# A change to a kernel

A Trainium2 kernel in raw Bass. Each change is traced through the code before it is run; then its result is given, and at the end why.

## The inputs

From the reference program:

~~~python
D_MODEL = 1024
BATCH = 1
SEQ = 256
DEPTH = 1
RET_HEADS = 4
RET_QK_DIM = 128
RET_V_DIM = 256
RET_CHUNK = 128
RET_QK_W = RET_HEADS * RET_QK_DIM
RET_V_W = RET_HEADS * RET_V_DIM
NA_HEADS = 8
NA_HEAD_DIM = 64
NA_W = NA_HEADS * NA_HEAD_DIM
GRID_W = 64
NA_WIN_ROWS = 8
NA_WIN_COLS = 16
NA_Q_BLOCK_COLS = 16
NA_K_BLOCK_COLS = 32
NA_REL_ROWS = 2 * NA_WIN_ROWS - 1
NA_REL_COLS = 2 * NA_WIN_COLS - 1
D_FF = 2816
RMS_EPS = 1e-6
ROPE_BASE = 10000.0
NEG_INF = -1e30
MIX_SPLITS = (RET_QK_W, RET_QK_W, RET_V_W, RET_V_W, NA_W, NA_W, NA_W, D_MODEL, D_MODEL)
MIX_IN_W = sum(MIX_SPLITS)
DEPTH_2 = 2
N_MIXERS = 2
N_A = (DEPTH_2 + 1) // 2
N_B = DEPTH_2 // 2
WIDTH = 3 * D_MODEL // 2
LRU_HEADS = 12
LRU_BLOCK = WIDTH // LRU_HEADS
CONV_A = 4
CONV_B = 3
LRU_C = 8.0
NORM_EPS = 1e-6
_drawn_inputs = setup_inputs
def setup_inputs(seed=0):
    out = dict(first_inputs(seed))
    for name, value in second_inputs(seed + 1).items():
        if name != "x":
            out[name + "_2"] = value
    return out
def setup_inputs(seed=0):
    import zlib
    import numpy as np
    out = dict(_drawn_inputs(seed))
    spreads = {}
    factors = {'na_rel_bias': 8.0,
     'ffn2_post_norm': 3.031,
     'norm_g_2': 3.491,
     'a_conv_b_2': 3.123,
     'a_gate_b_2': 8.0,
     'final_g_2': 2.836}
    for name, (base, spread) in spreads.items():
        noise = np.random.default_rng([zlib.crc32(name.encode()), seed]).standard_normal(out[name].shape)
        drawn = base * np.exp(spread * noise) if base else spread * noise
        out[name] = __import__('jax').numpy.asarray(drawn.astype(out[name].dtype))
    for name, factor in factors.items():
        out[name] = (out[name] * factor).astype(out[name].dtype)
    return out
~~~

## The kernel

This version passes the check below. Parts that the changes do not touch are left out, as marked.

~~~python
from contextlib import ExitStack
import numpy as np
import concourse.bass as bass
from concourse import mybir
F32 = mybir.dt.float32
F32R = mybir.dt.float32r
ALU = mybir.AluOpType
ACT = mybir.ActivationFunctionType
P = 128
S = 256
T = S // P
DM = 1024
# ... lines 13 to 16 left out
RH, RQ, RV = 4, 128, 256
NH, ND = 8, 64
GW, GR = 64, S // 64
WIN = 16
QB, KB = 16, 32
NB = GW // QB
KEY0 = [min(max(b * QB - WIN // 2, 0), GW - KB) for b in range(NB)]
KINDS = [0, 1, 1, 2]
UNITS = NH // 2 * NB
FIRST_UNIT = 7
REL_R, REL_C = 15, 31
EPS = 1e-6
BIG = 1e30
UNIT = 512
GROUP = 4 * UNIT
RING = 6
STAGES = [("f1_in", 22), ("f1_out", 11), ("mix_in", 26), ("na_out", 2), ("ret_out", 4), ("mix_out", 4),
# ... lines 34 to 36 left out
GROUPS = dict(STAGES)
ACC_READERS = {"f1_in": "V" * 2, "f1_out": "V", "mix_in": "AVVVVVVVVAAAA", "na_out": "V", "mix_out": "V",
               "f2_in": "V" * 2, "f2_out": "V", "a_in": "AA", "a_out": "V", "b_in": "V" * 2, "b_out": "V"}
ACC_ORDER = "".join(ACC_READERS.values())
FIRST_ACC = {}
for _name in ACC_READERS:
    FIRST_ACC[_name] = sum(len(v) for k, v in ACC_READERS.items() if k in FIRST_ACC)
FILL_COUNTS = [("f1_in", 2), ("t1", 4), ("rq", 2), ("rk", 2), ("rs", 4), ("rp", 4),
# ... lines 45 to 51 stand in the diff
STRAIGHT, CHUNKS = 4, 18
CHUNKS_BEFORE = {"f1_in": 0, "f2_in": CHUNKS}
A_STRAIGHT, A_PAIRS = 4, 8
B_STRAIGHT, B_PAIRS = 4, 20
RELEASE = []
for _name, _n in STAGES:
    for _g in range(_n):
        if _name in CHUNKS_BEFORE and _g >= STRAIGHT:
# ... lines 60 to 75 left out
NEXT_GROUP = [FIRST_GROUP[name] for name in ("f1_in", "mix_in", "f2_in", "a_in", "b_in")] + [NG]
# ... lines 77 to 83 left out
def build(nc, first_in, weights, x_turned_in, x_in, gain0_in, gains, rot_in, colmask_in, dist_in, decay_in, lam_in, bias_in, gate_w_in,
          gate_b_in, conv_a_in, conv_ab_in, conv_b_in, out):
    with ExitStack() as ctx:
        base = nc.sbuf_base + (-nc.sbuf_base) % 32
        cursor = [base]
        def at(name, shape, dt, offset):
            return nc.alloc_sbuf_tensor_at(name, shape, dt, offset=offset)
# ... lines 91 to 96 left out
        def sem(name):
            return ctx.enter_context(nc.semaphore(name))
# ... lines 99 to 115 left out
        logit = sb("logit", [P, 2 * RH + CH])
        ls = [sb(f"ls{i}", [P, 2 * RH + CH]) for i in range(5)]
# ... lines 118 to 129 left out
        ret_sumsq = sb("ret_sumsq", [P, T, RH])
        ret_std = sb("ret_std", [P, T, RH])
        ret_rstd = sb("ret_rstd", [P, T, RH])
# ... lines 133 to 135 left out
        area = cursor[0] + (base - cursor[0]) % 1024
# ... lines 137 to 145 left out
        prod = at("prod", [P, 2, T, 256], F32, area + 47104)
        gate_c = at("gate_c", [P, 2, S], F32, area + 51200)
        prod_c = at("prod_c", [P, 2, S], F32, area + 53248)
        warm = at("warm", [P, P + 256], F32, area + 63488)
        rstd0_diag = at("rstd0_diag", [P, T, P], F32, area + 65536)
        rstd0_row = at("rstd0_row", [P, S], F32, area + 66560)
        nqT = at("nqT", [P, UNITS, P], F32, area)
        nkT = at("nkT", [P, NH // 2, S], F32, area + 8192)
# ... lines 154 to 161 stand in the diff
        ynaT_hi = at("ynaT_hi", [P, NH // 2, S], F32R, area + 12288)
        ynaT_lo = at("ynaT_lo", [P, NH // 2, S], F32R, temp_at + 4096)
        decay = at("decay", [P, RH, T, S], F32, area + 32768)
        decay_lo = at("decay_lo", [P, RH, T, S], F32R, area + 32768)
# ... lines 166 to 172 stand in the diff
        stage = at("stage", [P, T, 512], F32, area + 53248)
        rot_b = at("rot_b", [P, T, 512], F32, area + 57344)
        dist = at("dist", [P, 2, T, S], F32, temp_at + 4096)
        bias_raw = at("bias_raw", [P, 2, GR, KB], F32, area + 61440)
        bias_m = at("bias_m", [P, 2, GR, KB], F32, area + 62464)
        neg_s = at("neg_s", [P, 2, P], F32, area + 63488)
        prob = at("prob", [P, 2, P], F32, temp_at)
        probT = at("probT", [P, 2, P], F32, temp_at + 1024)
# ... lines 181 to 197 left out
        acc = ctx.enter_context(nc.psum_tensor("acc", [P, T, 2, UNIT], F32))
        aux = ctx.enter_context(nc.psum_tensor("aux", [P, 4, UNIT], F32))
# ... lines 200 to 224 left out
        bank_hi = sem("bank_hi")
        bank_free = sem("bank_free")
# ... lines 227 to 256 left out
        rot_done = sem("rot_done")
# ... lines 258 to 264 left out
        nqk_copied = sem("nqk_copied")
# ... lines 266 to 357 left out
        def _(pool):
# ... lines 359 to 372 left out
            for dst, src in ((colmask, colmask_in), (conv_a, conv_a_in), (conv_ab, conv_ab_in),
                             (conv_b, conv_b_in), (gate_b, gate_b_in), (rot, rot_in)):
                pool.dma_start(dst[:], src).then_inc(consts_in, 16)
            pool.dma_start(logit[:, 0:2 * RH], decay_in.partition_broadcast(P)).then_inc(consts_in, 16)
            pool.dma_start(logit[:, 2 * RH:], lam_in).then_inc(consts_in, 16)
# ... lines 378 to 385 left out
            pool.wait_ge(bank_full, FIRST_FILL["t1"] + 4)
# ... lines 387 to 391 left out
            def mask_bias(s):
# ... lines 393 to 397 left out
                g.tensor_tensor(bias_m[:, s % 2], bias_raw[:, s % 2],
                                colmask[:, KINDS[s % NB]].unsqueeze(1).to_broadcast([P, GR, KB]), ALU.add).then_inc(bias_ready, 1)
# ... lines 400 to 403 left out
            for n in range(2 * T):
                t = n % T
                pool.wait_ge(acc_free_dve[t], ACC_ORDER[:FIRST_ACC["mix_in"] + (2, 5)[n // T]].count("V"))
                g.tensor_tensor(stage[:, t], stage[:, t], rot_b[:, t], ALU.add).then_inc(rot_done, 1)
# ... lines 408 to 411 left out
            pool.wait_ge(bank_full, FIRST_FILL["rp"] + RH)
# ... lines 413 to 419 left out
            def input_gates(chunks):
                for ch in chunks:
                    pool.wait_ge(g_taken, ch + 1)
                    step(g.tensor_tensor(ri[:, ch, 1], ri[:, ch, 1], u[:, ch], ALU.mult))
                    g.tensor_tensor(ri[:, ch, 1], ri[:, ch, 1], u[:, ch], ALU.add).then_inc(iu_ready, 1)
# ... lines 425 to 428 left out
        def _(act):
# ... lines 430 to 432 left out
            def round_group(g):
                act.wait_ge(landed[g % RING], 16 * (g // RING + 1))
                a.activation(w_hi[:, g % RING], raw[:, g % RING], ACT.Copy).then_inc(hi_done, 1)
# ... lines 436 to 439 left out
            def take_hi(stage_name, n, dst, bank, source=None, scale=1.0):
                act.wait_ge(bank_full, FIRST_FILL[stage_name] + n + 1)
                a.activation(dst, source if source is not None else aux[:, bank], ACT.Copy, scale=scale)\
                    .then_inc(bank_hi, 1)
            def norm(n, post, factor, stage_name):
# ... lines 445 to 461 left out
                def parts(t):
                    if n == 5:
                        return
                    for h in range(2):
                        take_hi(f"t{n}", 2 * t + h, xT_hi[:, 4 * h:4 * h + 4, t * P:(t + 1) * P], 2 * t + h,
                                source=aux[:, 2 * t + h].rearrange("p (c q) -> p c q", c=4))
# ... lines 468 to 482 left out
            def opening():
# ... lines 484 to 495 left out
                def round_unit(j):
                    act.wait_ge(unit_landed[j], 16)
                    part = slice(j * UNIT, (j + 1) * UNIT)
                    a.activation(w_hi[:, 0, part], raw[:, 0, part], ACT.Copy).then_inc(unit_hi, 1)
# ... lines 500 to 523 left out
            def swiglu(which, normed):
# ... lines 525 to 538 left out
                def hidden_hi(j, par):
                    act.wait_ge(bank_full, f0 + 1 + j)
                    dst = hT_hi[:, bass.ds(2 * j, 2), :] if not isinstance(j, int) else hT_hi[:, 2 * j:2 * j + 2, :]
                    a.activation(dst, aux[:, par].rearrange("p (c q) -> p c q", c=2), ACT.Copy).then_inc(bank_hi, 1)
                c_before = CHUNKS_BEFORE[st]
                def gate_second_part(n):
# ... lines 545 to 547 left out
                    a.activation(gate_c[:, n % 2], acc[:, n % 2, 0, S:2 * S], ACT.Copy).then_inc(gate_part, 1)
                def up_second_part(n):
                    act.wait_ge(chunk_full, c_before + n + 1)
                    a.activation(prod_c[:, n % 2], acc[:, n % 2, 1, S:2 * S], ACT.Copy).then_inc(up_part, 1)
# ... lines 552 to 554 left out
                def chunk_round(n):
                    act.wait_ge(prod_ready, c_before + n + 1)
                    a.activation(hT_hi[:, STRAIGHT + n, :], prod_c[:, n % 2], ACT.Copy).then_inc(chunk_hi, 1)
# ... lines 558 to 570 left out
                if g0 == 0:
                    act.wait_ge(rstd0_row_full, 1)
                    a.activation(rstd0_row[:], aux[:, 2, 0:S], ACT.Copy).then_inc(rstd0_row_ready, 1)
# ... lines 574 to 596 left out
            def pair_hi(p):
                act.wait_ge(o_full, NB * (p + 1))
                if p == 0:
                    act.wait_ge(nv_spread, 16 * NB * GR)
                for e in range(2):
                    i = a.activation(ynaT_hi[64 * e:64 * e + 64, p, :], aux[64 * e:64 * e + 64, 3, e * S:(e + 1) * S],
                                     ACT.Copy)
                i.then_inc(y_hi, 1)
            def ret_squares(h):
                act.wait_ge(bank_full, FIRST_FILL["rp"] + h + 1)
                for t in range(T):
                    i = a.activation(rot_b[:, t, 0:RV], aux[:, 0, t * RV:(t + 1) * RV], ACT.Square,
# ... lines 609 to 614 left out
            for c in range(13):
                for t in range(T):
                    par = c % 2
                    slot = 2 * c + t
                    round_to(g0 + 2 * c + 4 + t)
                    source = acc[:, t, par]
                    act.wait_ge(acc_full[t], c0 + c + 1)
                    if c == 0:
# ... lines 623 to 629 stand in the diff
                    elif c in (7, 8):
                        i = a.activation(y_ret[:, t, (c - 7) * 512:(c - 6) * 512], source, ACT.Tanh, scale=0.5)
                        i.then_inc(gate_ready[t], 1)
                    elif c >= 9:
                        dst, col = (m_ret, c - 9) if c < 11 else (m_na, c - 11)
                        act_frees(t, a.activation(dst[:, t, col * 512:(col + 1) * 512], source, ACT.Tanh, scale=0.5))
                    if 3 <= slot < 3 + RH:
# ... lines 637 to 642 stand in the diff
                    if 0 <= n < UNITS and n % NB == NB - 1:
                        pair_hi(n // NB)
                    if 13 <= slot < 13 + RH:
                        h = slot - 13
                        act.wait_ge(bank_free, FIRST_FILL["rs"] + h + 1)
                        a.activation(decay_hi[h][:], decay[:, h], ACT.Copy).then_inc(decay_hi_done, 1)
                    if 18 <= slot < 22:
                        ret_squares(slot - 18)
# ... lines 651 to 653 left out
                    if slot in (24, 25):
                        tt = slot - 24
                        for h in range(2):
                            bank = h
                            take_hi("yret", 2 * tt + h, yretT_hi[:, 4 * h:4 * h + 4, tt * P:(tt + 1) * P], bank,
                                    source=aux[:, bank].rearrange("p (c q) -> p c q", c=4))
            round_to(FIRST_GROUP["mix_out"] + 1)
            for t in range(T):
                for h in range(2):
                    take_hi("merged", 2 * t + h, xT_hi[:, 4 * h:4 * h + 4, t * P:(t + 1) * P], 2 * t + h,
                            source=aux[:, 2 * t + h].rearrange("p (c q) -> p c q", c=4), scale=0.5)
# ... lines 665 to 671 left out
            def conv_start(f):
# ... lines 673 to 676 left out
                source = aux[:, f % 2] if f < A_STRAIGHT else pair_bank(f - A_STRAIGHT)
                for k in range(2):
                    ch = 2 * f + k
                    a.activation(u[:, ch], source[:, k * S:(k + 1) * S], ACT.Identity,
                                 bias=conv_ab[:, ch:ch + 1], scale=conv_a[:, ch, 3:4]).then_inc(conv_head, 1)
            def gates_of(ch):
                act.wait_ge(g_full, ch + 1)
                for k in range(2):
                    i = a.activation(ri[:, ch, k], aux[:, 2 + ch % 2, k * S:(k + 1) * S],
# ... lines 686 to 693 left out
            def gated_hi(n):
                act.wait_ge(yg_ready, n + 1)
                a.activation(yT_hi[:, 2 * n:2 * n + 2, :], yg[n].rearrange("p (c q) -> p c q", c=2), ACT.Copy)\
                    .then_inc(bank_hi, 1)
# ... lines 698 to 701 left out
            def stage_columns(c, t):
                act.wait_ge(acc_full[t], c0 + c + 1)
                act_frees(t, a.activation(a_stage[c][:, t], acc[:, t, c], ACT.Copy))
# ... lines 705 to 766 left out
            def b_gates(j, par, t):
# ... lines 768 to 770 left out
                a.activation(b_gate[:, t, P:2 * P], acc[:, t, par, 3 * P:4 * P], ACT.Copy).then_inc(gate_ready[t], 1)
            def b_hi(j, par):
                act.wait_ge(b_y_ready, 1 + j)
                dst = yT_hi[:, j, :] if isinstance(j, int) else yT_hi[:, bass.ds(j, 1), :].rearrange("p a q -> p (a q)")
                a.activation(dst, b_y[:, par], ACT.Copy).then_inc(bank_hi, 1)
# ... lines 776 to 824 left out
        def _(dve):
# ... lines 826 to 850 left out
            def take_lo(stage_name, q, dst, hi, source, scale=None):
                dve.wait_ge(bank_hi, FIRST_SPLIT[stage_name] + q + 1)
                if scale is None:
                    i = v.tensor_tensor(dst, source, hi.bitcast(F32), ALU.subtract)
                else:
                    i = v.scalar_tensor_tensor(dst, source, scale, hi.bitcast(F32), ALU.mult, ALU.subtract)
                i.then_inc(bank_free, 1)
            def norm(n, post, factor, stage_name):
                posts = {1: 0, 2: 1, 3: 2}
                after = NEXT_GROUP[n]
                for t in range(T):
# ... lines 862 to 887 left out
                    if n < 5:
                        for h in range(2):
                            cols = slice(t * P, (t + 1) * P)
# ... lines 891 to 957 left out
            def swiglu(which):
# ... lines 959 to 967 left out
                def hidden_lo(j, par):
                    chunks = slice(2 * j, 2 * j + 2) if isinstance(j, int) else bass.ds(2 * j, 2)
                    dve.wait_ge(bank_hi, q0 + 1 + j)
                    v.tensor_tensor(hT_lo[:, chunks, :], aux[:, par].rearrange("p (c q) -> p c q", c=2),
                                    hT_hi[:, chunks, :].bitcast(F32), ALU.subtract).then_inc(bank_free, 1)
                c_before = CHUNKS_BEFORE[st]
                def chunk_gate(n):
                    b = n % 2
                    dve.wait_ge(gate_part, c_before + n + 1)
                    if which == "f1":
                        if n == 0:
                            dve.wait_ge(rstd0_row_ready, 1)
                        step(v.tensor_tensor(gate_c[:, b], acc[:, b, 0, 0:S], gate_c[:, b], ALU.add))
                        v.tensor_tensor(gate_c[:, b], gate_c[:, b], rstd0_row[:], ALU.mult).then_inc(gate_summed, 1)
                    else:
                        v.tensor_tensor(gate_c[:, b], acc[:, b, 0, 0:S], gate_c[:, b], ALU.add).then_inc(gate_summed, 1)
                def chunk_up(n):
                    b = n % 2
                    dve.wait_ge(up_part, c_before + n + 1)
                    v.tensor_tensor(prod_c[:, b], acc[:, b, 1, 0:S], prod_c[:, b], ALU.add).then_inc(up_summed, 1)
# ... lines 988 to 992 left out
                def chunk_low(n):
                    dve.wait_ge(chunk_hi, c_before + n + 1)
                    v.tensor_tensor(hT_lo[:, STRAIGHT + n, :], prod_c[:, n % 2], hT_hi[:, STRAIGHT + n, :].bitcast(F32),
                                    ALU.subtract).then_inc(chunk_lo, 1)
# ... lines 997 to 1025 left out
            def copy_fill(name, n, copies):
                dve.wait_ge(bank_full, FIRST_FILL[name] + n + 1)
                for k, (dst, src) in enumerate(copies):
                    i = v.tensor_copy(dst, src)
                i.then_inc(bank_free, 1)
            def heads_of(bank):
                return aux[:, bank].rearrange("p (c q) -> p c q", c=4)
            def rotate(t, par, n):
                source = acc[:, t, par].rearrange("p (h s i) -> p h s i", h=RH, s=2)
                turned = rot_b[:, t].rearrange("p (h s i) -> p h s i", h=RH, s=2)
                v.tensor_tensor(stage[:, t].rearrange("p (a i) -> p a i", a=2 * RH),
                                acc[:, t, par].rearrange("p (a i) -> p a i", a=2 * RH),
                                rot[:, t, 0:1].to_broadcast([P, 2 * RH, 64]), ALU.mult)
                v.tensor_tensor(turned[:, :, 0], source[:, :, 1], rot[:, t, 2:3].to_broadcast([P, RH, 64]), ALU.mult)
                i = v.tensor_tensor(turned[:, :, 1], source[:, :, 0], rot[:, t, 1:2].to_broadcast([P, RH, 64]),
                                    ALU.mult)
                i.then_inc(acc_free_dve[t], 1)
            for c in range(13):
                for t in range(T):
                    par, slot = c % 2, 2 * c + t
                    if 2 <= slot < 2 + RH:
                        dve.wait_ge(dist_in_s, 16)
                        for h in (slot - 2,):
                            step(v.tensor_scalar(decay[:, h], dist[:, 0], log_gamma[:, h:h + 1], None, ALU.mult))
                            v.scalar_tensor_tensor(decay[:, h].rearrange("p a q -> p (a q)"),
                                                   dist[:, 1].rearrange("p a q -> p (a q)"),
                                                   log_gamma[:, RH + h:RH + h + 1],
                                                   decay[:, h].rearrange("p a q -> p (a q)"), ALU.mult, ALU.add)\
# ... lines 1054 to 1064 left out
                    if slot in (3, 8, 9):
                        dve.wait_ge(acc_full[t], c0 + c + 1)
                        if c == 4:
                            dve.wait_ge(bank_full, FIRST_FILL["rq"] + t + 1)
                        rotate(t, par, T * (c // 4) + t)
                    if c == 2:
                        if t == 0:
                            dve.wait_ge(pad_set, 2)
                        for half in range(2):
                            p = 2 * t + half
                            dve.wait_ge(nqk_copied, p + 1)
                            queries = nqT[:, NB * p:NB * (p + 1)].rearrange("p b (e r c) -> p e r b c", e=2, r=GR)
                            for e in range(2):
# ... lines 1078 to 1084 stand in the diff
                        for half in range(2):
# ... lines 1086 to 1092 stand in the diff
                        dve.wait_ge(rv_hi_done, 2 * (c - 5) + t + 1)
                        v.tensor_tensor(rv_lo[:, t, part], acc[:, t, par], rv_hi[:, t, part].bitcast(F32), ALU.subtract)\
                            .then_inc(acc_free_dve[t], 1)
                    if c in (7, 8):
                        dve.wait_ge(gate_ready[t], 2 + c - 6)
                        part = y_ret[:, t, (c - 7) * 512:(c - 6) * 512]
                        v.scalar_tensor_tensor(part, part, 1.0, acc[:, t, par], ALU.add, ALU.mult)\
                            .then_inc(acc_free_dve[t], 1)
                        if c == 8 and t == 1:
# ... lines 1102 to 1109 stand in the diff
                        if s - 1 >= 2:
                            dve.wait_ge(o_full, s - 2)
                        v.tensor_copy(probT[:, (s - 1) % 2], aux[:, 2, 0:P]).then_inc(pT_copied, 1)
                    if 0 <= s < UNITS:
                        dve.wait_ge(s_full, s + 1)
                        dve.wait_ge(bias_ready, s + 1)
                        if s >= 2:
                            dve.wait_ge(p_ready, s - 1)
                        v.tensor_tensor_reduce(out=neg_s[:, s % 2], in0=aux[:, 1, 0:P],
                                               in1=bias_m[:, s % 2].rearrange("p a q -> p (a q)"), scale=-1.0,
                                               scalar=3e38, op0=ALU.add, op1=ALU.min,
                                               accum_out=neg_max[:, s:s + 1]).then_inc(s_reduced, 1)
                    if 12 <= slot < 16:
                        h = slot - 12
                        dve.wait_ge(bank_full, FIRST_FILL["rs"] + h + 1)
                        if h == 0:
                            dve.wait_ge(decay_done, RH)
                        flat = decay[:, h].rearrange("p a q -> p (a q)")
                        v.scalar_tensor_tensor(flat, aux[:, 0], RQ ** -0.5, flat, ALU.mult, ALU.mult)\
                            .then_inc(bank_free, 1)
                    if 14 <= slot < 14 + RH:
                        h = slot - 14
                        dve.wait_ge(decay_hi_done, h + 1)
                        v.tensor_tensor(decay_lo[:, h], decay[:, h], decay_hi[h][:].bitcast(F32), ALU.subtract)\
                            .then_inc(decay_lo_done, 1)
                    if 0 <= s - 2 < UNITS and (s - 2) % NB == NB - 1:
                        p = (s - 2) // NB
                        dve.wait_ge(y_hi, p + 1)
                        for e in range(2):
                            rows, cols = slice(64 * e, 64 * e + 64), slice(e * S, (e + 1) * S)
                            i = v.tensor_tensor(ynaT_lo[rows, p, :], aux[rows, 3, cols],
                                                ynaT_hi[rows, p, :].bitcast(F32), ALU.subtract)
                        i.then_inc(y_taken, 1)
                    if 18 <= slot < 22:
                        h = slot - 18
                        dve.wait_ge(ret_sq, h + 1)
                        for tt in range(T):
                            part = y_ret[:, tt, h * RV:(h + 1) * RV]
                            i = v.tensor_tensor(part, part, aux[:, 0, tt * RV:(tt + 1) * RV], ALU.mult)
                        i.then_inc(bank_free, 1)
                        if h == RH - 1:
                            dve.wait_ge(bank_free, FIRST_FILL["rp"] + RH)
                    if slot == 22:
                        dve.wait_ge(ret_std_s, 1)
                        step(v.reciprocal(ret_rstd[:], ret_std[:]))
                        for tt in range(T):
                            for h in range(RH):
# ... lines 1157 to 1159 left out
                    if slot in (24, 25):
                        tt = slot - 24
                        cols = slice(tt * P, (tt + 1) * P)
                        for h in range(2):
                            chunks = slice(4 * h, 4 * h + 4)
                            take_lo("yret", 2 * tt + h, yretT_lo[:, chunks, cols], yretT_hi[:, chunks, cols],
                                    heads_of(h))
            low_to(FIRST_GROUP["ret_out"] + 4)
            for t in range(T):
                dve.wait_ge(acc_full[t], FIRST_ACC["na_out"] + 1)
                dve.wait_ge(acc_free_act[t], ACC_ORDER[:FIRST_ACC["na_out"]].count("A"))
                v.scalar_tensor_tensor(m_na[:, t], m_na[:, t], 1.0, acc[:, t].rearrange("p h n -> p (h n)"),
                                       ALU.add, ALU.mult).then_inc(acc_free_dve[t], 1)
            for t in range(T):
# ... lines 1174 to 1177 left out
                for h in range(2):
                    part = slice(h * 512, (h + 1) * 512)
                    step(v.scalar_tensor_tensor(m_ret[:, t, part], m_ret[:, t, part], 1.0, aux[:, 2 * t + h],
                                                ALU.add, ALU.mult))
                    v.tensor_tensor(m_ret[:, t, part], m_ret[:, t, part], m_na[:, t, part], ALU.add)\
# ... lines 1183 to 1187 left out
                for h in range(2):
                    cols, chunks = slice(t * P, (t + 1) * P), slice(4 * h, 4 * h + 4)
                    take_lo("merged", 2 * t + h, xT_lo[:, chunks, cols], xT_hi[:, chunks, cols], heads_of(2 * t + h),
# ... lines 1191 to 1195 left out
            def conv_rest(f):
                dve.wait_ge(conv_head, 2 * f + 2)
                source = aux[:, f % 2] if f < A_STRAIGHT else pair_bank(f - A_STRAIGHT)
                for lag in (1, 2, 3):
                    for k in range(2):
                        ch = 2 * f + k
                        i = v.scalar_tensor_tensor(u[:, ch, lag:], source[:, k * S:(k + 1) * S - lag],
                                                   conv_a[:, ch, 3 - lag:4 - lag], u[:, ch, lag:], ALU.mult, ALU.add)
                        if k == 1 and lag < 3:
                            step(i)
                i.then_inc(bank_free if f < A_STRAIGHT else pair_taken, 1)
            def with_rate(m):
                four = slice(4 * m, 4 * m + 4)
                dve.wait_ge(et_ready, 8 * m + 8)
                dve.wait_ge(iu_ready, 4 * m + 4)
                v.scalar_tensor_tensor(ri[:, four, 1], av[:, four], 1.0, ri[:, four, 1], ALU.add, ALU.mult)\
                    .then_inc(q_ready, 1)
            def scans(m):
                four = slice(4 * m, 4 * m + 4)
# ... lines 1215 to 1229 left out
            def gated_lo(n):
                dve.wait_ge(bank_hi, FIRST_SPLIT["gate"] + n + 1)
# ... lines 1232 to 1294 left out
            def b_short_conv(j, par):
# ... lines 1296 to 1302 left out
                v.tensor_tensor(b_y[:, par], aux[:, par, 0:S], b_conv[:], ALU.mult).then_inc(b_y_ready, 1)
            def b_lo(j, par):
                dve.wait_ge(bank_hi, q0 + 1 + j)
                one = (slice(j, j + 1) if isinstance(j, int) else bass.ds(j, 1))
                v.tensor_tensor(yT_lo[:, one, :].rearrange("p a q -> p (a q)"), b_y[:, par],
                                yT_hi[:, one, :].rearrange("p a q -> p (a q)").bitcast(F32), ALU.subtract)\
                    .then_inc(bank_free, 1)
# ... lines 1310 to 1358 left out
            def final_norm():
# ... lines 1360 to 1370 left out
                for h in range(2):
# ... lines 1372 to 1376 left out
                    v.tensor_tensor(x[:, 1, part], acc[:, 1, h], x[:, 1, part], ALU.add).then_inc(x_half_ready, 1)
# ... lines 1378 to 1392 left out
        def _(pe):
            m = nc.tensor
            def product(dst, hi, lo, k, t, slot, unit, first, last):
                cols = slice(t * P, (t + 1) * P)
# ... lines 1397 to 1473 left out
            def wait_operand(fills):
                pe.wait_ge(bank_free, fills)
# ... lines 1476 to 1499 left out
            def norm_transposes(n):
                def run(t):
                    for h in range(2):
                        pe.wait_ge(xn_ready, 4 * n + 2 * t + h + 1)
                        if FIRST_FILL[f"t{n}"]:
                            pe.wait_ge(bank_free, FIRST_FILL[f"t{n}"])
# ... lines 1506 to 1541 left out
            def swiglu(which, n):
# ... lines 1543 to 1547 left out
                def hidden_transposes(j, par):
                    for t in range(T):
                        pe.wait_ge(acc_free_dve[t], prods0 + 1 + j)
                    pe.wait_ge(bank_free, f0 if isinstance(j, int) and j < 2 else f0 - 1 + j)
                    for c in range(2):
                        for t in range(T):
                            i = m.transpose(aux[:, par, c * S + t * P:c * S + (t + 1) * P],
# ... lines 1555 to 1557 left out
                def chunk(c):
# ... lines 1559 to 1564 left out
                    for half in range(2):
                        dst = acc[:, c % 2, half]
                        for k in range(KD):
                            w = slice(2 * P * k + P * half, 2 * P * k + P * (half + 1))
                            m.matmul(dst, w_hi[:, slot, w], xT[:, k].rearrange("p a q -> p (a q)"),
                                     start=k == 0, stop=False)
                            i = m.matmul(dst[:, 0:S], w_lo[:, slot, w], xT[:, k, 0], start=False, stop=k == KD - 1)
# ... lines 1572 to 1581 left out
                def wait_chunk(g):
                    if g < STRAIGHT // 2:
                        pe.wait_ge(bank_free, f0 + g + 1)
# ... lines 1585 to 1590 left out
            def transposes(bank, source, n_free):
                pe.wait_ge(bank_free, n_free)
                for c in range(4):
                    i = m.transpose(aux[:, bank, c * P:(c + 1) * P], source[:, c * P:(c + 1) * P], ident[:])
                i.then_inc(bank_full, 1)
            def pair_group(c, t):
                g = g0 + 2 * c + t
                pe.wait_ge(lo_done, g + 1)
                for half in range(2):
                    dst = acc[:, t, half]
                    for k in range(KD):
                        w = slice(2 * P * k + P * half, 2 * P * k + P * (half + 1))
                        m.matmul(dst, w_hi[:, g % RING, w], xT[:, k].rearrange("p a q -> p (a q)"),
                                 start=k == 0, stop=False)
                        i = m.matmul(dst[:, 0:S], w_lo[:, g % RING, w], xT[:, k, 0], start=False, stop=k == KD - 1)
                i.then_inc(acc_full[t], 1)
            def scores(s):
                p, b = s // NB, s % NB
# ... lines 1609 to 1612 left out
                if s == NB * 2:
                    pe.wait_ge(acc_free_dve[1], ACC_ORDER[:c0 + 4].count("V"))
                keys = nkT[:, p].rearrange("p (r c) -> p r c", r=GR)[:, :, KEY0[b]:KEY0[b] + KB]
                m.matmul(aux[:, 1, 0:P].rearrange("p (r c) -> p r c", r=GR), nqT[:, s], keys,
                         start=True, stop=True).then_inc(s_full, 1)
            def prob_transposes(s):
# ... lines 1619 to 1621 left out
                m.transpose(aux[:, 2, 0:P], prob[:, s % 2], ident[:]).then_inc(pT_full, 1)
            def attend(s):
                p, b = s // NB, s % NB
                pe.wait_ge(pT_copied, s + 1)
                if s == 0:
                    pe.wait_ge(nv_spread, 16 * NB * GR)
                elif b == 0:
                    pe.wait_ge(y_taken, p)
                tokens = aux[:, 3].rearrange("p (a c) -> p a c", c=GW)[:, :, b * QB:(b + 1) * QB]
                m.matmul(tokens, nv_b[b][:, p * P:(p + 1) * P], probT[:, s % 2].rearrange("p (a c) -> p a c", c=QB),
                         start=True, stop=True).then_inc(o_full, 1)
            def extras(slot):
                if slot in (6, 7, 10, 11):
                    t = slot % 2
                    n = slot - 6 if slot < 10 else slot - 8
                    pe.wait_ge(rot_done, n + 1)
                    transposes(0, stage[:, t], FIRST_FILL["rq"] + n)
                if 12 <= slot < 16:
# ... lines 1640 to 1647 stand in the diff
                    pe.wait_ge(bank_free, FIRST_FILL["rp"] + h)
                    if h == 0:
                        for t in range(T):
                            pe.wait_ge(acc_free_dve[t], ACC_ORDER[:c0 + 7].count("V"))
                    pe.wait_ge(decay_lo_done, h + 1)
                    cols = slice(h * RV, (h + 1) * RV)
                    for t in range(T):
                        dst, q = aux[:, 0, t * RV:(t + 1) * RV], slice(t * P, (t + 1) * P)
                        for k in range(T):
                            m.matmul(dst, decay_hi[h][:, k, q], rv_hi[:, k, cols], start=k == 0, stop=False)
                            m.matmul(dst, decay_lo[:, h, k, q], rv_hi[:, k, cols], start=False, stop=False)
                            i = m.matmul(dst, decay_hi[h][:, k, q], rv_lo[:, k, cols], start=False, stop=k == T - 1)
# ... lines 1660 to 1667 left out
                if slot in (24, 25):
                    t = slot - 24
                    pe.wait_ge(y_ret_ready, t + 1)
                    for h in range(2):
                        transposes(h, y_ret[:, t, h * 512:(h + 1) * 512],
                                   FIRST_FILL["yret"] + 2 * t)
# ... lines 1674 to 1690 left out
            def aux_target(t, half):
                return aux[:, 2 * t + half]
            def merged_transposes(t):
                for h in range(2):
                    pe.wait_ge(merged_ready, 2 * t + h + 1)
                    bank = 2 * t + h
                    for c in range(4):
                        i = m.transpose(aux[:, bank, c * P:(c + 1) * P],
                                        m_ret[:, t, (4 * h + c) * P:(4 * h + c + 1) * P], ident[:])
                    i.then_inc(bank_full, 1)
            pe.wait_ge(bank_free, FIRST_FILL["yret"] + 4)
# ... lines 1702 to 1706 left out
            for t in range(T):
                wait_acc_free(pe, t, FIRST_ACC["mix_out"])
                for n in range(4):
                    pe.wait_ge(bank_free, FIRST_FILL["merged"] + 2 * t + n // 2 + 1)
# ... lines 1711 to 1717 left out
            def staged_transposes(c):
                for t in range(T):
                    wait_acc_free(pe, t, c0 + c + 1)
                for f in (2 * c, 2 * c + 1):
                    pe.wait_ge(bank_free, f0 + max(0, f - 1))
                    for j in range(2):
                        for t in range(T):
                            col = (2 * (f % 2) + j) * P
                            i = m.transpose(aux[:, f % 2, j * S + t * P:j * S + (t + 1) * P],
                                            a_stage[c][:, t, col:col + P], ident[:])
                    i.then_inc(bank_full, 1)
            def lru_gates(ch):
                if ch < 8:
                    pe.wait_ge(bank_free, f0 + ch // 2 + 1)
# ... lines 1732 to 1737 left out
                for k in range(2):
                    i = m.matmul(aux[:, 2 + ch % 2, k * S:(k + 1) * S], gate_w[:, ch, k], u[:, ch], start=True, stop=True)
                i.then_inc(g_full, 1)
            def pair_product(b, half):
# ... lines 1742 to 1748 left out
                dst, slot = pair_bank(b)[:, half * S:(half + 1) * S], g % RING
                for k in range(KD):
                    w = slice(2 * P * k + P * half, 2 * P * k + P * (half + 1))
# ... lines 1752 to 1772 left out
            def b_transposes(j, par):
                for t in range(T):
                    pe.wait_ge(acc_free_dve[t], n_dve + 1 + j)
                if isinstance(j, int) and j < 2:
                    pe.wait_ge(bank_free, f0)
# ... lines 1778 to 1784 left out
            def b_pair(n):
# ... lines 1786 to 1791 left out
                for half in range(2):
                    dst = acc[:, n % 2, half]
# ... lines 1794 to 1805 left out
            out_stage("b_out", yT_hi, yT_lo, CH, lambda n: pe.wait_ge(bank_free, f0 + 2 * n + 2),
                      free=lambda t: pe.wait_ge(b_summed, B_PAIRS - 1 + t))
def _stream(inputs):
# ... lines 1809 to 1815 left out
    def rows(w):
# ... lines 1817 to 1840 left out
def _bias_windows(rel):
    rows = rel[:, REL_R // 2 - (GR - 1):REL_R // 2 + GR]
# ... lines 1843 to 1895 left out
~~~

## The check

Each version is built for the chip and then run in the instruction-level simulator with its race detector on. The run must end, and the outputs must be finite and agree with the reference within bounds. A version can fail by a data race, a semaphore race, a deadlock, NaN or inf, wrong values, a read of memory that it has not written, or a refusal by the build. The simulator fills memory that was never written with NaN and refuses most reads of bytes that still belong to an earlier tile.

## Change 1, to the kernel above

~~~diff
--- before.py
+++ after.py
@@ -45,7 +45,7 @@
                ("yret", 4), ("merged", 4), ("t2", 4), ("f2_in", 2), ("t3", 4),
                ("a_in", 4), ("t4", 4), ("b_in", 12)]
 FIRST_FILL = {name: sum(n for _, n in FILL_COUNTS[:i]) for i, (name, _) in enumerate(FILL_COUNTS)}
-SPLIT_COUNTS = [("f1_in", 2), ("t1", 4), ("yret", 4), ("merged", 4), ("t2", 4),
+SPLIT_COUNTS = [("f1_in", 2), ("t1", 4), ("rq", 2), ("rk", 2), ("yret", 4), ("merged", 4), ("t2", 4),
                 ("f2_in", 2), ("t3", 4), ("gate", 6), ("t4", 4), ("b_in", 12)]
 FIRST_SPLIT = {name: sum(n for _, n in SPLIT_COUNTS[:i]) for i, (name, _) in enumerate(SPLIT_COUNTS)}
 WARM = 4
@@ -154,8 +154,10 @@
         nv = at("nv", [P, T, NH * ND], F32, area + 12288)
         yretT_hi = at("yretT_hi", [P, KD, S], F32R, area)
         yretT_lo = at("yretT_lo", [P, KD, S], F32R, area + 24576)
-        rqT = at("rqT", [P, RH, S], F32, area + 16384)
-        rkT = at("rkT", [P, RH, S], F32, area + 20480)
+        rqT_hi = at("rqT_hi", [P, RH, S], F32R, area + 16384)
+        rkT_hi = at("rkT_hi", [P, RH, S], F32R, area + 20480)
+        rqT_lo = [at(f"rqT_lo{n}", [P, RH // 2, S], F32R, area + 43008 + 4096 * n) for n in range(2)]
+        rkT_lo = at("rkT_lo", [P, RH, S], F32R, area + 57344)
         m_ret = at("m_ret", [P, T, DM], F32, area + 16384)
         rv_hi = at("rv_hi", [P, T, RH * RV], F32R, area + 24576)
         rv_lo = at("rv_lo", [P, T, RH * RV], F32R, gains_at)
@@ -166,7 +168,7 @@
         decay_hi = [at(f"decay_hi{h}", [P, T, S], F32R, place)
                     for h, place in enumerate((area + 53248, area + 55296, area, area + 2048))]
         m_na = at("m_na", [P, T, DM], F32, area + 32768)
-        nqk_part = at("nqk_part", [P, T, 2, S], F32, area + 40960)
+        nqk_part = [at(f"nqk_part{t}", [P, 2, S], F32, area + 40960 + 4096 * t) for t in range(T)]
         y_ret = at("y_ret", [P, T, RH * RV], F32, area + 40960)
         nv_b = [at(f"nv_b{b}", [P, NH * ND], F32, place)
                 for b, place in enumerate((area + 49152, area + 51200, area + 64512, temp_at + 2048))]
@@ -623,7 +625,7 @@
                         act_frees(t, a.activation(nv[:, t], source, ACT.Copy))
                     elif c in (2, 3):
                         for half in range(2):
-                            a.activation(nqk_part[:, t, half], acc[:, t, half, S:2 * S], ACT.Copy,
+                            a.activation(nqk_part[t][:, half], acc[:, t, half, S:2 * S], ACT.Copy,
                                          scale=ND ** -0.5 if c == 3 else 1.0).then_inc(nqk_copied, 1)
                     elif c in (5, 6):
                         a.activation(rv_hi[:, t, (c - 5) * 512:(c - 4) * 512], source, ACT.Copy).then_inc(rv_hi_done, 1)
@@ -637,6 +639,10 @@
                         h = slot - 3
                         act.wait_ge(decay_arg, h + 1)
                         a.activation(decay[:, h], decay[:, h], ACT.Exp).then_inc(decay_done, 1)
+                    if slot in (6, 7, 10, 11):
+                        name, dst = ("rq", rqT_hi) if slot < 10 else ("rk", rkT_hi)
+                        take_hi(name, t, dst[:, :, t * P:(t + 1) * P], 0,
+                                source=aux[:, 0].rearrange("p (c q) -> p c q", c=4))
                     if 0 <= slot - FIRST_UNIT < UNITS:
                         exp_step(slot - FIRST_UNIT)
                     n = slot - FIRST_UNIT - 2
@@ -1078,7 +1084,7 @@
                                 rows = slice(64 * e, 64 * e + 64)
                                 i = v.tensor_tensor(queries[rows, e],
                                                     acc[rows, t, half, 0:S].rearrange("p (r b c) -> p r b c", r=GR, b=NB),
-                                                    nqk_part[rows, t, half].rearrange("p (r b c) -> p r b c", r=GR, b=NB),
+                                                    nqk_part[t][rows, half].rearrange("p (r b c) -> p r b c", r=GR, b=NB),
                                                     ALU.add)
                         i.then_inc(acc_free_dve[t], 1)
                     if c == 3:
@@ -1086,7 +1092,7 @@
                             p = 2 * t + half
                             dve.wait_ge(nqk_copied, 4 + p + 1)
                             i = v.scalar_tensor_tensor(nkT[:, p], acc[:, t, half, 0:S], ND ** -0.5,
-                                                       nqk_part[:, t, half], ALU.mult, ALU.add)
+                                                       nqk_part[t][:, half], ALU.mult, ALU.add)
                         i.then_inc(acc_free_dve[t], 1)
                     if c in (5, 6):
                         part = slice((c - 5) * 512, (c - 4) * 512)
@@ -1102,8 +1108,17 @@
                             for tt in range(T):
                                 dve.wait_ge(acc_free_dve[tt], ACC_ORDER[:c0 + c + 1].count("V"))
                     if slot in (6, 7, 10, 11):
-                        name, dst = ("rq", rqT) if slot < 10 else ("rk", rkT)
-                        copy_fill(name, t, [(dst[:, :, t * P:(t + 1) * P], heads_of(0))])
+                        cols = slice(t * P, (t + 1) * P)
+                        if slot < 10:
+                            dve.wait_ge(bank_hi, FIRST_SPLIT["rq"] + t + 1)
+                            for n in range(2):
+                                heads = slice(2 * n, 2 * n + 2)
+                                i = v.tensor_tensor(rqT_lo[n][:, :, cols], heads_of(0)[:, heads],
+                                                    rqT_hi[:, heads, cols].bitcast(F32), ALU.subtract)
+                            i.then_inc(bank_free, 1)
+                        else:
+                            dve.wait_ge(rot_done, 2 * T)
+                            take_lo("rk", t, rkT_lo[:, :, cols], rkT_hi[:, :, cols], heads_of(0))
                     s = slot - FIRST_UNIT
                     if 0 <= s - 1 < UNITS:
                         dve.wait_ge(pT_full, s)
@@ -1640,8 +1655,10 @@
                     h = slot - 12
                     pe.wait_ge(bank_free, FIRST_FILL["rs"] + h)
                     for k in range(T):
-                        i = m.matmul(aux[:, 0, k * S:(k + 1) * S], rkT[:, h, k * P:(k + 1) * P], rqT[:, h, :],
-                                     start=True, stop=True)
+                        dst, keys = aux[:, 0, k * S:(k + 1) * S], slice(k * P, (k + 1) * P)
+                        m.matmul(dst, rkT_hi[:, h, keys], rqT_hi[:, h, :], start=True, stop=False)
+                        m.matmul(dst, rkT_lo[:, h, keys], rqT_hi[:, h, :], start=False, stop=False)
+                        i = m.matmul(dst, rkT_hi[:, h, keys], rqT_lo[h // 2][:, h % 2, :], start=False, stop=True)
                     i.then_inc(bank_full, 1)
                 if 18 <= slot < 22:
                     h = slot - 18
~~~

### Trace

1. Hunks, in order.
- `SPLIT_COUNTS` gains `("rq", 2), ("rk", 2)` after `t1`, so every later `FIRST_SPLIT` rises by 4 (semaphore `bank_hi`).
- `rqT`/`rkT` (F32) become `rqT_hi`/`rkT_hi` (F32R) at the same offsets. New are `rqT_lo[0]`, `rqT_lo[1]` and `rkT_lo`.
- `nqk_part` becomes two tensors of [P,2,256] at area+40960 and area+45056.
- Scalar: its `nqk_part` writes are re-indexed, and a `take_hi` is added at slots 6, 7, 10, 11 on aux bank 0.
- Vector: its `nqk_part` reads are re-indexed, and `copy_fill` is replaced by subtractions. A wait `rot_done >= 2 * T` is added for rk.
- Tensor: each "rs" product becomes three F32R matmuls.

2. Bytes relative to area. `nqk_part[0]` is 2*256*4 = 2048 B, 40960..43008; `nqk_part[1]` is 45056..47104. `rqT_lo[0]` is [P,2,256], 43008..45056; `rqT_lo[1]` is 47104..49152. These four tile the old 8192 B of `nqk_part` exactly, and `nv_b[0]` starts at 49152. `decay` and `m_na` end at 40960. `rkT_lo` is 4096 B, 57344..61440, exactly the bytes of `rot_b`; `bias_raw` begins at 61440. The new aliases in view are therefore `rqT_lo` with `y_ret` and with the older `prod`, and `rkT_lo` with `rot_b`.

3. Do the `bank_hi` counts hold? Scalar increments it for t1, then t=0,1 at slots 6,7, then t=0,1 at slots 10,11, then yret at slots 24,25. In view nothing else on that queue increments it in between: `rv_hi` uses `rv_hi_done` and the pair step uses `y_hi`. With B = `FIRST_SPLIT["rq"]`, vector waits B+1 and B+2 for rq, and B+3 and B+4 for rk. The yret waits start at B+5, which is the next increment. The counts agree.

4. `bank_free` and `bank_full`. `copy_fill` waited `bank_full` and incremented `bank_free` once per fill. Now scalar waits `bank_full >= FIRST_FILL[name]+t+1`, and vector waits for scalar through `bank_hi`. Vector still increments once: `i.then_inc(bank_free, 1)` follows both n trips, and `take_lo` increments once. So scalar's and vector's reads of bank 0 are ordered, and the next transposes wait on `bank_free`: rq+0, rq+1, rq+2, rq+3 at slots 6, 7, 10, 11. No two engines can meet in bank 0 here.

5. Could the new wait on scalar close a cycle? At slot 6 scalar first does `round_to`, the two c=3 copies and the exponential for h=3, then `take_hi`. That needs tensor's transposes, which need `rot_done >= 1`, which needs pool n=0 and vector's freeing of slot 2. None of these is behind scalar's slot 6 work. At slot 10, `exp_step(3)` stands behind `take_hi`. Vector asks for `pT_full >= 3` at slot 10, so it needs the transpose of unit 2, whose probabilities come from `exp_step(2)` at slot 9. Vector's take of rk comes before its reduction for s=3, while scalar's `take_hi` comes before the exponential of s=3. The order of `extras` against the transposes in tensor's outer loop is left out, but only a tensor wait on unit 3 placed before `extras(10)` would block, and vector's schedule does not ask for that one until slot 11.

6. The added `dve.wait_ge(rot_done, 2 * T)`, value 4. Pool increments once per n in `range(2 * T)`, four in total. n=3 waits for the free of c=4, t=1, which vector gives in `rotate` at slot 9, before slot 10. Pool's bias steps around the loop are partly left out; masking unit 2, which vector needs at slot 9, depends on nothing as late as slot 10. The value is reachable with no dependence on vector's slot 10.

7. Is `rot_b` dead when `rkT_lo` is written? The slot 10 write covers columns 0:128 of all four heads, so bytes of both `rot_b[:,0]` and `rot_b[:,1]`. Waiting for only three pool additions would leave a race; four cover both last reads, `stage[:, t] + rot_b[:, t]` at n=2 and n=3. The later overwrite is `ret_squares(0)` at slot 18, `rot_b[:, t, 0:RV]`. It waits `bank_full >= FIRST_FILL["rp"]+1`, an increment on a tensor instruction behind all four "rs" fills. Matmuls complete in program order by the Trainium skill's TensorE page, so the alias is safe on that side too.

8. `rqT_lo` against `y_ret`, rows of 1024 floats. c=7 writes 40960..43008 (slot 14, t=0) and 45056..47104 (slot 15, t=1), which are the `nqk_part` bytes. c=8 writes 43008..45056 at slot 16 and 47104..49152 at slot 17. Tensor reads `rqT_lo[0]` for h=0,1 at slots 12,13 and `rqT_lo[1]` for h=2,3 at slots 14,15. Scalar waits `acc_full[t] >= c0 + 9`, incremented by the slot 16 and 17 products, after `extras(15)`. This likely explains the split into two tensors: a single contiguous one from area+43008 would have met c=7.

9. `nqk_part` itself: the c=2 copies land at slots 4,5 and the c=3 copies at 6,7 in the same tensor. Is vector's c=2 read finished? `pair_group` for c=3 refills both halves of `acc[:, t]`, which must first be freed by the increment on vector's final c=2 addition (the wait stands in left-out lines); scalar then waits that product's `acc_full`. `rqT_lo` writes at slots 6,7 touch other bytes.

10. `rqT_hi` and `rkT_hi` are now written by scalar. Earlier users of 16384..24576 and of `prod` precede the t1 frees, and the transpose fill waits `bank_free >= FIRST_FILL["rq"]`, so scalar inherits that order through `bank_full`. `m_ret` overwrites them at slots 18 to 21, after the "rs" products and after vector's reads.

11. Shapes: `heads_of(0)[:, heads]` is [128,2,128]; `rqT_lo[n][:, :, cols]` and `rqT_hi[:, heads, cols]` match. `rqT_lo[h // 2][:, h % 2, :]` maps h=0→(0,0), 1→(0,1), 2→(1,0), 3→(1,1), the heads written. Both t halves exist by slot 12, since h=0 waits four frees. Every operand byte is written.

12. Matmuls: k=0 runs start, middle, stop in columns 0:256, then k=1 starts in 256:512. The second start clears the bank's bits only after the first group is complete, and clears no data, so both sums stand. Stationary [128,128] and moving [128,256] F32R follow the forms of `decay_lo` and `rv_hi`; one PSUM tensor input per vector instruction is legal. The dropped term is lo*lo, negligible beside the hi part, and the scale `RQ ** -0.5` is applied later as before.

13. Weighing: no fault stands. The riskiest access is vector's slot 10 write of `rkT_lo` over `rot_b`, closed by `dve.wait_ge(rot_done, 2 * T)`; next is `y_ret` over `rqT_lo`, closed by `acc_full` at slots 16 and 17. Residual risk lies in the left-out users of these bytes and in the tensor loop order. The forecast is a pass.

Verdict before the run: it passes the check (chance of passing: 87 in 100).

### Result

The version passed the check. It also gave the right result on a Trainium2 chip.

## Why change 1 passed

A near version failed with a data race:

~~~text
RaceCondition: Single-core race (core 0)
WRITE(rqT_lo0_106) without proper synchronization with prior op READ(nqk_part_121) which is DVE instruction #213, but this WRITE is only synchronized with DVE instructions through #211.
Prior Instruction I-2334 : DVE TensorTensor wait:S[nqk_copied]>=3 out=[dt.float32@nqT_99_set+1024:[[2048, 64], [16, 4], [128, 4], [1, 16]]] in=[dt.float32@acc_set+1024:[[2048, 64], [1, 256]], dt.float32@nqk_part_121_set+512:[[1024, 64], [1, 256]]] op=AluOpType.add 
[cut]
~~~

From that version to this one:

~~~diff
--- before.py
+++ after.py
@@ -169,5 +169,5 @@
                     for h, place in enumerate((area + 53248, area + 55296, area, area + 2048))]
         m_na = at("m_na", [P, T, DM], F32, area + 32768)
-        nqk_part = at("nqk_part", [P, T, 2, S], F32, area + 40960)
+        nqk_part = [at(f"nqk_part{t}", [P, 2, S], F32, area + 40960 + 4096 * t) for t in range(T)]
         y_ret = at("y_ret", [P, T, RH * RV], F32, area + 40960)
         nv_b = [at(f"nv_b{b}", [P, NH * ND], F32, place)
@@ -626,5 +626,5 @@
                     elif c in (2, 3):
                         for half in range(2):
-                            a.activation(nqk_part[:, t, half], acc[:, t, half, S:2 * S], ACT.Copy,
+                            a.activation(nqk_part[t][:, half], acc[:, t, half, S:2 * S], ACT.Copy,
                                          scale=ND ** -0.5 if c == 3 else 1.0).then_inc(nqk_copied, 1)
                     elif c in (5, 6):
@@ -1085,5 +1085,5 @@
                                 i = v.tensor_tensor(queries[rows, e],
                                                     acc[rows, t, half, 0:S].rearrange("p (r b c) -> p r b c", r=GR, b=NB),
-                                                    nqk_part[rows, t, half].rearrange("p (r b c) -> p r b c", r=GR, b=NB),
+                                                    nqk_part[t][rows, half].rearrange("p (r b c) -> p r b c", r=GR, b=NB),
                                                     ALU.add)
                         i.then_inc(acc_free_dve[t], 1)
@@ -1093,5 +1093,5 @@
                             dve.wait_ge(nqk_copied, 4 + p + 1)
                             i = v.scalar_tensor_tensor(nkT[:, p], acc[:, t, half, 0:S], ND ** -0.5,
-                                                       nqk_part[:, t, half], ALU.mult, ALU.add)
+                                                       nqk_part[t][:, half], ALU.mult, ALU.add)
                         i.then_inc(acc_free_dve[t], 1)
                     if c in (5, 6):
~~~

The tightest place is the vector engine's write of `rqT_lo[0]` at slot 6, into area+43008..45056. In the near version `nqk_part` was one [P, T, 2, S] tensor of 2*2*256*4 = 4096 B, 40960..45056, so its t=1 row was exactly those bytes. The message names WRITE(rqT_lo0) against DVE #213, the slot 5 addition reading `nqk_part` at element 512 (t=1, half 0) under `nqk_copied>=3`. The write was ordered only through #211, so queue order did not count. The message sets this rule for the check; the Trainium skill's Vector engine page likewise says a DRAIN does not make a same-engine read-after-write safe, though this pair is a read followed by a write.

The line `area + 40960 + 4096 * t` moves the t=1 row to 45056..47104, and t=0 ends at 43008 where `rqT_lo[0]` begins. It also keeps scalar's slot 7 copy of c=3, t=1 off `rqT_lo[0]`; that overwrite in the near version was not run to a result. The kernel before the change had the single `nqk_part`, but its `rqT` and `rkT` lay at area+16384..24576.

The `rkT_lo` write over `rot_b` is held by `dve.wait_ge(rot_done, 2 * T)`.

The trace in hindsight. Steps 2 and 9 decided it: the byte ranges, and "`rqT_lo` writes at slots 6,7 touch other bytes". Step 2 is false in "tile the old 8192 B of `nqk_part` exactly": the old tensor took 4096 B, 40960..45056, and the 8192 B range up to 49152 is that of `y_ret`. That size hid why `nqk_part` was split. Steps 5, 6, 9 and 10 rested partly on left-out lines: tensor's loop order, Pool's bias steps, the acc-free wait and the earlier users. The pass settles those doubts for the check, the added `rot_done` wait included.

To carry over. When a new buffer that the vector engine writes is fitted around one that the same engine has just read, compute both ranges in bytes from shape and dtype; an overlap needs a completion wait or an explicit drain even on one queue, because the checker does not take the vector engine's issue order as order.
